# A change to a kernel

A Trainium2 kernel in Tile for eight cores. Each change is traced through the code before it is run; then its result is given, and at the end why.

## The inputs

From the reference program:

~~~python
D_MODEL = 2048
BATCH = 1
SEQ = 1024
DEPTH = 1
ATT_HEAD_DIM = D_MODEL // 16
ATT_HEADS = 8
ATT_KV_HEADS = 2
ATT_WIDTH = ATT_HEADS * ATT_HEAD_DIM
ATT_KV_WIDTH = ATT_KV_HEADS * ATT_HEAD_DIM
WINDOW = 128
ATT_BLOCK = 128
ROPE_THETA = 10000.0
M_HEADS = 4
M_V_DIM = D_MODEL // 8
M_QK_DIM = M_V_DIM // 2
M_WIDTH = M_HEADS * M_V_DIM
M_QK_WIDTH = M_HEADS * M_QK_DIM
M_CHUNK = 64
MIX_WIDTH = ATT_WIDTH + M_WIDTH
IN_SIZES = (ATT_WIDTH, ATT_KV_WIDTH, ATT_KV_WIDTH, M_QK_WIDTH, M_QK_WIDTH, M_WIDTH, M_WIDTH, 4 * M_HEADS)
IN_WIDTH = ATT_WIDTH + 2 * ATT_KV_WIDTH + 2 * M_QK_WIDTH + 2 * M_WIDTH + 4 * M_HEADS
N_EXPERTS = 16
EXPERT_FF = D_MODEL // 2
CAPACITY_FACTOR = 2
EPS = 1e-6
kernel_name = "hymba_style_swa_mlstm_ec_moe_encoder"
_drawn_inputs = setup_float32
def setup_float32(seed: int = 0) -> dict:
    key = jax.random.key(0)
    ks = jax.random.split(key, 16)
    f32 = jnp.float32
    nrm = lambda k, shape, scale: jax.random.normal(k, shape, f32) * scale
    f_bias = jnp.linspace(3.0, 6.0, M_HEADS, dtype=f32)
    gate_noise = nrm(ks[5], (DEPTH, 4, M_HEADS), 0.1)
    b_gates = gate_noise + jnp.stack([jnp.zeros((M_HEADS,), f32), jnp.zeros((M_HEADS,), f32), f_bias, f_bias])[None]
    return {
        "x": nrm(ks[0], (BATCH, SEQ, D_MODEL), 1.0),
        "c": nrm(ks[1], (BATCH, D_MODEL), 1.0),
        "w_ada": nrm(ks[2], (DEPTH, D_MODEL, 6 * D_MODEL), 0.5 * D_MODEL ** -0.5),
        "b_ada": nrm(ks[3], (DEPTH, 6 * D_MODEL), 0.01),
        "w_in": nrm(ks[4], (DEPTH, D_MODEL, IN_WIDTH), D_MODEL ** -0.5),
        "b_gates": b_gates,
        "q_gain": 1.0 + nrm(ks[6], (DEPTH, ATT_HEAD_DIM), 0.1),
        "k_gain": 1.0 + nrm(ks[7], (DEPTH, ATT_HEAD_DIM), 0.1),
        "sink": nrm(ks[8], (DEPTH, ATT_HEADS), 1.0),
        "m_gain": 1.0 + nrm(ks[9], (DEPTH, M_WIDTH), 0.1),
        "w_out": nrm(ks[10], (DEPTH, MIX_WIDTH, D_MODEL), MIX_WIDTH ** -0.5),
        "w_router": nrm(ks[11], (DEPTH, D_MODEL, N_EXPERTS), D_MODEL ** -0.5),
        "w_gate": nrm(ks[12], (DEPTH, N_EXPERTS, D_MODEL, EXPERT_FF), D_MODEL ** -0.5),
        "w_up": nrm(ks[13], (DEPTH, N_EXPERTS, D_MODEL, EXPERT_FF), D_MODEL ** -0.5),
        "w_down": nrm(ks[14], (DEPTH, N_EXPERTS, EXPERT_FF, D_MODEL), EXPERT_FF ** -0.5),
    }
def setup_float32(seed=0):
    import zlib
    import numpy as np
    out = dict(_drawn_inputs(seed))
    spreads = {}
    factors = {'b_ada': 5.603, 'q_gain': 8.0, 'k_gain': 8.0, 'sink': 8.0, 'm_gain': 4.556}
    for name, (base, spread) in spreads.items():
        noise = np.random.default_rng([zlib.crc32(name.encode()), seed]).standard_normal(out[name].shape)
        drawn = base * np.exp(spread * noise) if base else spread * noise
        out[name] = __import__('jax').numpy.asarray(drawn.astype(out[name].dtype))
    for name, factor in factors.items():
        out[name] = (out[name] * factor).astype(out[name].dtype)
    return out
def setup_inputs():
    return {k: jnp.asarray(v).astype(jnp.bfloat16) for k, v in setup_float32(0).items()}
~~~

## The kernel

This version passes the check below. Parts that the changes do not touch are left out, as marked.

~~~python
import numpy as np
import ml_dtypes
import concourse.bass as bass
from concourse import mybir
from concourse.libnrt import (
    TRN2_NUM_CORES_PER_NODE, PhysicalAddress, get_dma_mask_from_physical, logical_to_physical_core_id,
)
from concourse.kernels.custom_comms.mesh import tile_mesh_einops_device
F32 = mybir.dt.float32
BF = mybir.dt.bfloat16
AF = mybir.ActivationFunctionType
OP = mybir.AluOpType
AX = mybir.AxisListType
ALL = ("core_a", "core_b", "hbm")
GROUPS = [list(range(8))]
EPS = 1e-6
QS = 128.0 ** -0.5
NEG = -1.0e30
def input_shard_spec():
    return {
        "x": (None, ALL, None),
        "w_gate": (None, ALL, None, None),
        "w_up": (None, ALL, None, None),
        "w_down": (None, ALL, None, None),
    }
# ... lines 26 to 46 left out
def kernel(tc, ins, outs):
    nc = tc.nc
    V, S, G, PE, SP = nc.vector, nc.scalar, nc.gpsimd, nc.tensor, nc.sync
# ... lines 50 to 59 left out
    def coll(out, in_, pat, kind, stream):
        tile_mesh_einops_device(tc, out, in_, replica_groups=GROUPS, stream=stream, **{kind: pat})
# ... lines 62 to 93 left out
    h2all_d = nc.dram_tensor("h2all", [1024, 2048], BF)
    modsend_d = nc.dram_tensor("modsend", [1024], BF)
    modall_d = nc.dram_tensor("modall", [8 * 1024], BF)
# ... lines 97 to 99 left out
    ):
        KB = 1024
        def bt(shape, dt, off, name):
            return big.tile(shape, dt, offset=off, name=name)
        idb = cp.tile([128, 2, 128], BF, name="idb")
        ident, onesb = idb[:, 0, :], idb[:, 1, :]
        cf = cp.tile([128, 5, 128], F32, name="cf")
        iota = cp.tile([128, 1], F32, name="iota")
        mhalf = cp.tile([128, 4], F32, name="mhalf")
        V.memset(mhalf[:], -0.5)
        one1 = cp.tile([1, 1], F32, name="one1")
        V.memset(one1[:], 1.0)
        modT = cp.tile([128, 8, 4], F32, name="modT")
# ... lines 113 to 117 left out
        payp = tc.sbuf_pool(name="payp", bufs=1, side="right")
        paypool = payp.__enter__()
        payload = paypool.tile([128, 8, 258], BF, name="payload", tag="payload")
        cbc = tc.sbuf_pool(name="cb", bufs=1, side="right")
        cbp = cbc.__enter__()
        cg = cbp.tile([128, 8, 128], BF, name="cg")
        sg = cbp.tile([128, 8, 128], BF, name="sg")
        sink = cp.tile([128, 1], F32, name="sink")
        wr = cp.tile([128, 16, 16], BF, name="wr")
        ca32 = cp.tile([128, 16], F32, name="ca32")
        wgt = cbp.tile([128, 16, 16], BF, name="wgt")
        ca = cp.tile([128, 16], BF, name="ca")
        ppc = tc.psum_pool(name="pbp", bufs=1)
        pp = ppc.__enter__()
        def ps_mm():
            return pp.tile([128, 512], F32, tag="mm", name="mm", bufs=2)
        def ps_tr():
            return pp.tile([128, 1024], BF, tag="tr", name="tr", bufs=1)
        def ps_st(dt=F32):
            return pp.tile([128, 1024 if dt == F32 else 2048], dt, tag="st", name="st", bufs=1)
        def ps_pv():
            return pp.tile([128, 512], F32, tag="pv", name="pv", bufs=2)
        def after(dma, ev):
            tc.add_manual_dep(dma.ins, ev.ins.name,
                              mybir.DependencyInfo(mybir.DependencyClass.Sync, mybir.DependencyReason.DATA),
                              reason="prefetch pacing")
        def rstd(out, ssum, n):
            G.tensor_scalar(out, ssum, 1.0 / n, EPS, OP.mult, OP.add)
            G.tensor_tensor(out, out, mhalf[:, 0:out.shape[-1]], OP.pow)
        def ada(t, ps, h0=0, nh=2):
            for k in range(16):
                PE.matmul(ps, lhsT=ca[:, k:k + 1], rhs=t[:, k, h0:h0 + nh].rearrange("p c n -> p (c n)"),
                          start=(k == 0), stop=(k == 15))
# ... lines 151 to 157 left out
        bg = cbp.tile([128, 16], BF, name="bg")
        xo = cbp.tile([128, 16, 128], BF, name="xo")
        gsb = cbp.tile([128, 8, 16], F32, name="gsb")
        qks = cbp.tile([128, 1024], BF, name="qks")
        mqk = cbp.tile([128, 2, 1024], BF, name="mqk")
        rope1 = cbp.tile([128, 2, 64], F32, name="rope1")
        gk = cbp.tile([128, 128], BF, name="gk")
        mask = cbp.tile([128, 3, 128], F32, name="mask")
        sinkb = cp.tile([128, 1], BF, name="sinkb")
        mgain = cbp.tile([128, 128], BF, name="mgain")
        bav = b_ada.rearrange("o (c n) -> o c n", c=6)
        onec = onesb[0:1, 0:1]
        with tc.sbuf_pool(name="pa", bufs=1) as pa:
            x_sb = pa.tile([128, 2048], BF, name="x_sb")
            SP.dma_start(out=x_sb[:], in_=x_d[0])
            c_sb = pa.tile([128, 16], BF, name="c_sb")
# ... lines 174 to 177 left out
            ba = pa.tile([1, 2, 256], BF, name="ba")
            SP.dma_start(out=ba[:], in_=bav[:, 0:2, bass.ds(pid * 256, 256)])
            e1 = pa.tile([128, 16], F32, name="e1")
# ... lines 181 to 185 left out
            sq = pa.tile([128, 2048], BF, name="sq")
            ss = pa.tile([128, 1], F32, name="ss")
            S.activation(sq[:], x_sb[:], AF.Square, accum_out=ss[:])
            rr = pa.tile([128, 1], F32, name="rr")
            rstd(rr[:], ss[:], 2048)
            xn = pa.tile([128, 2048], BF, name="xn")
            for h in range(2):
                V.tensor_scalar_mul(xn[:, h * 1024:(h + 1) * 1024], x_sb[:, h * 1024:(h + 1) * 1024], rr[:])
            xsend = pa.tile([128, 16, 128], BF, name="xsend")
            mps = ps_pv()
            def ada_col(j):
                for k in range(16):
                    PE.matmul(mps[:, j:j + 1], lhsT=adat[0][:, k, j // 2, (j % 2) * 128:(j % 2 + 1) * 128], rhs=ca[:, k:k + 1],
                              start=(k == 0), stop=False)
                PE.matmul(mps[:, j:j + 1], lhsT=ba[0:1, j // 2, (j % 2) * 128:(j % 2 + 1) * 128], rhs=onec, start=False, stop=True)
            def spin(n, src):
                w = ps_mm()
                for _ in range(n):
                    PE.matmul(w[:, 0:256], lhsT=ident, rhs=src, start=True, stop=True)
# ... lines 205 to 211 left out
            msend = pa.tile([128, 4], F32, name="msend")
# ... lines 213 to 220 left out
            def mod(k):
                return modT[:, k // 2, 2 + k % 2:3 + k % 2], modT[:, k // 2, k % 2:k % 2 + 1]
# ... lines 223 to 227 left out
            rope = pa.tile([128, 2, 8, 64], F32, name="rope")
            gq = pa.tile([128, 128], BF, name="gq")
            def mod_x(ks):
                for k in ks:
                    sc_, sh_ = mod(k)
                    if k % 8 in (2, 5):
                        S.activation(xT[:, :, k, :], xT[:, :, k, :], AF.Identity, bias=sh_, scale=sc_)
                    else:
                        V.tensor_scalar(xT[:, :, k, :], xT[:, :, k, :], sc_, sh_, OP.mult, OP.add)
# ... lines 237 to 240 left out
            gown = pa.tile([128, 16], F32, name="gown")
# ... lines 242 to 257 left out
            def gate_chain():
                V.tensor_tensor(gsb[:], gsb[:], bg[:].rearrange("p (o f) -> p o f", o=1).to_broadcast([128, 8, 16]), OP.add)
                gt = cbp.tile([128, 4, 8], F32, name="gt")
# ... lines 261 to 263 left out
                ab = cbp.tile([128, 16], F32, name="ab")
# ... lines 265 to 267 left out
                lf = cbp.tile([128, 16], F32, name="lf")
                V.scalar_tensor_tensor(lf[:], fz, 0.0, ab[:], OP.min, OP.subtract)
                pre = cbp.tile([128, 16], F32, name="pre")
                V.memset(pre[:], 0.0)
                zer = cbp.tile([128, 8], F32, name="zer")
# ... lines 273 to 281 left out
                Fs = cbp.tile([128, 2, 8], F32, name="Fs")
                V.tensor_copy(Fs[:], Fp[:, 0:16].rearrange("p (d b) -> p d b", d=2))
                A = cbp.tile([128, 64], F32, name="A")
# ... lines 285 to 290 left out
                AT = cbp.tile([64, 128], F32, name="AT")
                V.tensor_copy(AT[:], atp[0:64, 0:128])
                R1 = cbp.tile([64, 128], F32, name="R1")
# ... lines 294 to 296 left out
                bm = cbp.tile([64, 1], F32, name="bm")
# ... lines 298 to 302 left out
                bmr = cbp.tile([1, 64], F32, name="bmr")
                V.tensor_copy(bmr[:], bmp[0:1, 0:64])
                px = cbp.tile([1, 64], F32, name="px")
# ... lines 306 to 311 left out
                pxc = cbp.tile([64, 1], F32, name="pxc")
                V.tensor_copy(pxc[:], pxp[0:64, 0:1])
                MR = cbp.tile([64, 128], F32, name="MR")
                V.tensor_scalar_max(MR[:], R1[:], pxc[:])
                yield
                NB = bt([128, 2, 8, 128], F32, 0, "NB")
# ... lines 318 to 328 left out
                thr = cbp.tile([128, 2, 8], F32, name="thr")
# ... lines 330 to 346 left out
            kvs = cbp.tile([128, 4, 128], BF, name="kvs")
            mv = cbp.tile([128, 8, 132], BF, name="mv")
# ... lines 349 to 351 left out
            def kv_mm():
                kvq["ps"] = pp.tile([128, 512], F32, tag="gv", name="kvp", bufs=1)
                for k in range(16):
                    PE.matmul(kvq["ps"][:], lhsT=xo[:, k, :], rhs=wkv[:, k, :], start=(k == 0), stop=(k == 15))
                    if k in (5, 11):
                        next(chain)
                ck = pa.tile([128, 2, 128], F32, name="ck")
                for h in range(2):
                    V.tensor_tensor(ck[:, 0, h * 64:(h + 1) * 64], rope1[:, 0], gk[:, h * 64:(h + 1) * 64], OP.mult)
                V.scalar_tensor_tensor(ck[:, 1, 0:64], rope1[:, 1], -1.0, gk[:, 64:128], OP.mult, OP.mult)
                V.tensor_tensor(ck[:, 1, 64:128], rope1[:, 1], gk[:, 0:64], OP.mult)
                kvq["ck"] = ck
            def kv_post():
                kvp, ck = kvq["ps"], kvq["ck"]
                ss2 = pa.tile([128, 2], F32, name="ss2k")
                kr = pa.tile([128, 2, 128], F32, name="kr")
                ktok = pa.tile([128, 2, 128], BF, name="ktok")
# ... lines 369 to 379 left out
            def kv_tail():
                tr = ps_tr()
                for z in range(2):
                    PE.transpose(tr[:, z * 128:(z + 1) * 128], kvq["ktok"][:, z, :], ident)
                V.tensor_copy(kvs[:, 0:2, :], tr[:, 0:256].rearrange("p (z t) -> p z t", z=2))
                coll(kvr[:], kvs[:], "R p z f -> S p R z f", "repeat", "kv")
# ... lines 386 to 395 left out
            gf = pa.tile([128, 2, 128], F32, name="gf")
# ... lines 397 to 400 left out
                gv = gf[:, 0, h * 64:(h + 1) * 64].rearrange("p (o f) -> p o f", o=1).to_broadcast([128, 8, 64])
                gw = gf[:, 1, (1 - h) * 64:(2 - h) * 64].rearrange("p (o f) -> p o f", o=1).to_broadcast([128, 8, 64])
                V.tensor_tensor(cg[:, :, h * 64:(h + 1) * 64], rope[:, 0], gv, OP.mult)
                V.tensor_tensor(sg[:, :, h * 64:(h + 1) * 64], rope[:, 1], gw, OP.mult)
        def pass2(b, ps, k0, k1):
            for k in range(k0, k1):
                ev = PE.matmul(ps[:, 0:384], lhsT=xT[:, b, k, :], rhs=wl[:, k, 128:512], start=(k == 0), stop=(k == 15))
            return ev
        wov = w_out.rearrange("(k p) n -> p k n", p=128)
        wg_v = [ins["w_gate"][0, e].rearrange("(k p) f -> p k f", p=128) for e in range(2)]
        wu_v = [ins["w_up"][0, e].rearrange("(k p) f -> p k f", p=128) for e in range(2)]
        wd_v = [ins["w_down"][0, e].rearrange("(k p) f -> p k f", p=128) for e in range(2)]
        def load_w(view, off, name, nk, nf, evs=()):
            if off is None:
                t = s4p.tile([128, nk, nf], BF, name=name, tag=name)
            else:
                t = bt([128, nk, nf], BF, off, name)
            for q in range(4):
                d = SP.dma_start(out=t[:, q * nk // 4:(q + 1) * nk // 4, :], in_=view[:, q * nk // 4:(q + 1) * nk // 4, :])
                if q < len(evs):
                    after(d, evs[q])
            return t
        with (
            tc.sbuf_pool(name="pb", bufs=1) as pb,
            tc.sbuf_pool(name="pb2", bufs=2) as pb2,
        ):
            adat.append(bt([128, 16, 2, 256], BF, O3 + 16 * KB, "ada1"))
            adat.append(bt([128, 16, 2, 256], BF, 48 * KB, "ada2"))
            kvl = pb.tile([128, 8, 2, 128], BF, name="kvl")
            W = pb.tile([128, 8, 9, 128], BF, name="W")
            sig = pb.tile([128, 8, 128], BF, name="sig")
            V.tensor_copy(sink[:], sinkb[:])
            mgh = pb.tile([128, 128], F32, name="mgh")
            V.tensor_scalar_mul(mgh[:], mgain[:], 0.5)
            qT = pb.tile([128, 1024], BF, name="qT")
            ssq = pb.tile([128, 8], F32, name="ssq")
            pre_chunks = []
            for c2 in (2, 1):
                for h in range(2):
                    pre_chunks.append((adat[c2][:, :, h, :], ada_v[:, :, c2 * 2 + h, bass.ds(pid * 256, 256)]))
            for c in (1, 2, 3, 4, 5, 6, 7):
                pre_chunks.append((c, wov[:, c * 2:c * 2 + 2, :]))
            def prefetch(ev, n=1):
                for _ in range(n):
                    if pre_chunks:
                        o_, i_ = pre_chunks.pop(0)
                        if isinstance(o_, int):
                            wo[o_] = bt([128, 2, 2048], BF, o_ * 8 * KB, f"wo{o_}")
                            o_ = wo[o_][:]
                        d = SP.dma_start(out=o_, in_=i_)
                        if ev is not None:
                            after(d, ev)
            br = pb.tile([1, 1024], BF, name="br")
            gvb = {}
            def gemv(c2, j0=0, j1=4):
                if not gvb:
                    gvb[0] = pp.tile([128, 512], F32, tag="gv", name="gv", bufs=1)
                for j in range(j0, j1):
                    o = gvb[0][:, (c2 - 1) * 4 + j:(c2 - 1) * 4 + j + 1]
                    for k in range(16):
                        PE.matmul(o, lhsT=adat[c2][:, k, j // 2, (j % 2) * 128:(j % 2 + 1) * 128], rhs=ca[:, k:k + 1],
                                  start=(k == 0), stop=False)
                    f = (c2 - 1) * 512 + j * 128
                    PE.matmul(o, lhsT=br[0:1, f:f + 128], rhs=onec, start=False, stop=True)
            def gemv_out():
                mc = pb.tile([128, 8], F32, name="mc")
                V.tensor_copy(mc[:], gvb[0][:, 0:8])
                mt = pp.tile([128, 512], F32, tag="gv", name="mt", bufs=1)
                PE.transpose(mt[0:8, 0:128], mc[:], cf[:, 0, :])
                mr = pb.tile([8, 128], BF, name="mr")
                S.copy(mr[:], mt[0:8, 0:128])
                SP.dma_start(out=modsend_d[:].rearrange("(j n) -> j n", j=8), in_=mr[:])
            def mlstm_d(j):
                D = pb2.tile([128, 9, 128], BF, name="D")
                if j > 0:
                    S.activation(D[:, 0:j, :], NB[:, 1, 0:j, :], AF.Exp, bias=A[:, 32 + j:33 + j], scale=-1.0)
                S.activation(D[:, j:8, :], NB[:, 0, j:8, :], AF.Exp, bias=A[:, j:j + 1], scale=-1.0)
                S.activation(D[:, 8, :], NB[:, 1, j, :], AF.Exp, bias=A[:, 32 + j:33 + j], scale=-1.0)
                G.affine_select(D[:, j, :], D[:, j, :], pattern=[[1, 128]], compare_op=OP.is_ge, fill=0.0, base=0,
                                channel_multiplier=-1)
                G.affine_select(D[:, 8, :], D[:, 8, :], pattern=[[-1, 128]], compare_op=OP.is_ge, fill=0.0, base=0,
                                channel_multiplier=1)
                return D
            def mlstm_st(j):
                st = ps_st()
                for h in range(2):
                    PE.matmul(st[:, h * 512:(h + 1) * 512], lhsT=mqk[:, 1, j * 128:(j + 1) * 128],
                              rhs=mqk[:, 0, h * 512:(h + 1) * 512], start=True, stop=True)
                return st
            def mlstm_w(j, st, D):
                V.scalar_tensor_tensor(W[:, j, 0:8, :], st[:].rearrange("p (b t) -> p b t", b=8), QS, D[:, 0:8, :], OP.mult, OP.mult)
                V.scalar_tensor_tensor(W[:, j, 8, :], st[:, j * 128:(j + 1) * 128], QS, D[:, 8, :], OP.mult, OP.mult)
            def post2(b, ps):
                ss1 = pb2.tile([128, 1], F32, name="ss1")
                junk = pb2.tile([128, 128], BF, name="junk")
                S.activation(junk[:], ps[:, 128:256], AF.Square, accum_out=ss1[:])
                S.copy(mv[:, b, 0:128], ps[:, 0:128])
                th = pb2.tile([128, 128], F32, name="th")
                ev = S.activation(th[:], ps[:, 256:384], AF.Tanh, scale=0.5)
                rstd(ss1[:], ss1[:], 128)
                return lambda: post2b(b, ps, ss1, th, ev)
            def post2b(b, ps, ss1, th, ev):
                r1 = pb2.tile([128, 128], F32, name="r1")
                r2 = pb2.tile([128, 128], F32, name="r2")
                rk = pb2.tile([128, 128], BF, name="rk")
                V.scalar_tensor_tensor(r1[:], ps[:, 128:256], ss1[:], cg[:, b, :], OP.mult, OP.mult)
                V.scalar_tensor_tensor(r2[:, 0:64], ps[:, 192:256], ss1[:], sg[:, b, 0:64], OP.mult, OP.mult)
                V.scalar_tensor_tensor(r2[:, 64:128], ps[:, 128:192], ss1[:], sg[:, b, 64:128], OP.mult, OP.mult)
                (V if b in (0, 1, 7) else G).tensor_tensor(rk[:], r1[:], r2[:], OP.add)
                V.scalar_tensor_tensor(sig[:, b, :], th[:], 1.0, mgh[:], OP.add, OP.mult)
                return rk, ev
            def q_tr(b, rk):
                tr = ps_tr()
                PE.transpose(tr[:, 0:128], rk[:], ident)
                V.tensor_copy(qT[:, b * 128:(b + 1) * 128], tr[:, 0:128])
            def span(n):
                lo, hi = max(n - 1, 0), min(n + 1, 7)
                return lo, hi - lo + 1
            def att_a1(n):
                lo, nk = span(n)
                L = nk * 128
                mo_ = lo - (n - 1)
                sp = ps_pv()
                for q in range(nk):
                    PE.matmul(sp[:, q * 128:(q + 1) * 128], lhsT=qT[:, n * 128:(n + 1) * 128], rhs=kvl[:, lo + q, 0, :],
                              start=True, stop=True)
                return sp
            def att_a2(n, sp):
                lo, nk = span(n)
                L = nk * 128
                mo_ = lo - (n - 1)
                sm = pb2.tile([128, 384], F32, name="sm")
                mx = pb2.tile([128, 1], F32, name="mx")
                V.tensor_tensor_reduce(sm[:, 0:L], sp[:, 0:L], mask[:, mo_:mo_ + nk, :].rearrange("p a b -> p (a b)"),
                                       1.0, sink[:], OP.add, OP.max, mx[:])
                V.tensor_scalar_mul(mx[:], mx[:], -1.0)
                P = pb2.tile([128, 384], BF, name="P")
                rs = pb2.tile([128, 2], F32, name="rs")
                def acts():
                    S.activation(P[:, 0:L], sm[:, 0:L], AF.Exp, bias=mx[:], accum_out=rs[:, 0:1])
                    S.activation(rs[:, 1:2], sink[:], AF.Exp, bias=mx[:])
                def fin():
                    ri = pb2.tile([128, 1], F32, name="ri")
                    V.tensor_tensor(ri[:], rs[:, 0:1], rs[:, 1:2], OP.add)
                    V.reciprocal(ri[:], ri[:])
                    fev[n] = V.tensor_scalar_mul(P[:, 0:L], P[:, 0:L], ri[:])
                    return P
                return acts, fin
            def att_b(n, P):
                lo, nk = span(n)
                L = nk * 128
                tr = ps_tr()
                for q in range(nk):
                    PE.transpose(tr[:, q * 128:(q + 1) * 128], P[:, q * 128:(q + 1) * 128], ident)
                PT = pb2.tile([128, 384], BF, name="PT")
                V.tensor_copy(PT[:, 0:L], tr[:, 0:L])
                return PT
            def att_c(n, PT):
                lo, nk = span(n)
                po = ps_pv()
                for q in range(nk):
                    PE.matmul(po[:, 0:128], lhsT=kvl[:, lo + q, 1, :], rhs=PT[:, q * 128:(q + 1) * 128],
                              start=(q == 0), stop=(q == nk - 1))
                return S.copy(payload[:, n, 0:128], po[:, 0:128])
            def o1(p):
                if p % 2 == 0:
                    t = ps_st()
                    pvs = [t[:, 0:512], t[:, 512:1024]]
                else:
                    pvs = [ps_mm()[:], ps_mm()[:]]
                ii = (2 * p, 2 * p + 1)
                for i, pv2 in zip(ii, pvs):
                    pf, pbk = pv2[:, 0:256], pv2[:, 256:512]
                    for j in range(i + 1):
                        PE.matmul(pf[:, 0:129], lhsT=W[:, j, i, :], rhs=mv[:, j, 0:129], start=(j == 0), stop=(j == i))
                    for j in range(i, 8):
                        PE.matmul(pbk[:, 0:129], lhsT=W[:, j, 8 if j == i else i, :], rhs=mv[:, j, 0:129], start=(j == i), stop=(j == 7))
                def fin():
                    dens = [pv2.rearrange("p (d f) -> p d f", d=2)[:, :, 128] for pv2 in pvs]
                    dns = [pb2.tile([128, 2], F32, name=f"dn{p % 2}") for _ in ii]
                    for z, i in enumerate(ii):
                        V.scalar_tensor_tensor(dns[z][:], dens[z], -1.0, thr[:, :, i], OP.mult, OP.max)
                    for z in range(2):
                        V.tensor_tensor(dns[z][:], dens[z], dns[z][:], OP.max)
                    for z in range(2):
                        V.reciprocal(dns[z][:], dns[z][:])
                    h1s = [pb2.tile([128, 128], F32, name=f"h1{p % 2}") for _ in ii]
                    for z in range(2):
                        ev = S.mul(h1s[z][:], pvs[z][:, 0:128], dns[z][:, 0:1])
                    osts[p] = (pvs, dns, h1s)
                    return ev
                return fin
            def o2(p):
                pvs, dns, h1s = osts[p]
                hms = [pb2.tile([128, 128], F32, name="r2" if p % 2 else "r1") for _ in range(2)]
                for z in range(2):
                    V.scalar_tensor_tensor(hms[z][:], pvs[z][:, 256:384], dns[z][:, 1:2], h1s[z][:], OP.mult, OP.add)
                hgs[p] = []
                for z in range(2):
                    i = 2 * p + z
                    junk2 = pb2.tile([128, 128], BF, name="junk")
                    S.activation(junk2[:], hms[z][:], AF.Square, accum_out=ssq[:, i:i + 1])
                    hg = pb2.tile([128, 128], BF, name=f"hg{p % 2}")
                    (V if p == 3 else G).tensor_tensor(hg[:], hms[z][:], sig[:, i, :], OP.mult)
                    hgs[p].append(hg)
            def o3(p):
                tr = ps_tr()
                for z in range(2):
                    PE.transpose(tr[:, z * 128:(z + 1) * 128], hgs[p][z][:], ident)
                return V.tensor_copy(payload[:, 2 * p:2 * p + 2, 128:256], tr[:, 0:256].rearrange("p (z t) -> p z t", z=2))
            fev = {}
            rks, Ps, PTs, hgs, sts, Ds, sps, pss, osts, obank = {}, {}, {}, {}, {}, {}, {}, {}, {}, {}
            def in_(n):
                return 0 <= n < 8
            for it in range(0, 8):
                pss[it] = ps_mm()
                ev = pass2(it, pss[it], 0, 8)
                if it == 0:
                    after(SP.dma_start(out=iota[:], in_=iota_d[:]), ev)
                    SP.dma_start(out=wr[:], in_=ins["w_router"][0].rearrange("(k p) e -> p k e", p=128))
                    SP.dma_start(out=mask[:], in_=mask_d[:])
                    SP.dma_start(out=br[:].rearrange("o (c n) -> o c n", c=4), in_=bav[:, 2:6, bass.ds(pid * 256, 256)])
                    prefetch(None, 2)
                    pass2(it, pss[it], 8, 16)
                    sts[0] = mlstm_st(0)
                    continue
                post = post2(it - 1, pss[it - 1])
                if it == 1:
                    Ds[0] = mlstm_d(0)
                if it == 2:
                    rks[1], ev = post()
                mlstm_w(it - 1, sts[it - 1], Ds[it - 1])
                if it == 1:
                    rks[0], ev = post()
                    V.tensor_copy(kvl[:], kvr[:].rearrange("p r (z h) f -> p r z h f", z=2)[:, :, :, bass.ds(kvh, 1), :]
                                  .rearrange("p r z o f -> p r z (o f)"))
                if it >= 3:
                    acts, fin = att_a2(it - 3, sps[it - 3])
                    acts()
                Ds[it] = mlstm_d(it)
                if it > 2:
                    rks[it - 1], ev = post()
                prefetch(ev, 2 if it in (1, 2, 3, 7) else 1 if it == 4 else 0)
                if it >= 4:
                    PTs[it - 4] = att_b(it - 4, Ps[it - 4])
                if it >= 3:
                    Ps[it - 3] = fin()
                if it == 2:
                    q_tr(0, rks[0])
                pass2(it, pss[it], 8, 16)
                sts[it] = mlstm_st(it)
                if it >= 2:
                    sps[it - 2] = att_a1(it - 2)
                if 3 <= it < 7:
                    gemv(2, it - 3, it - 2)
                if it == 7:
                    gemv(1, 0, 1)
                if it >= 2:
                    q_tr(it - 1, rks[it - 1])
                if it >= 4:
                    att_c(it - 4, PTs[it - 4])
            def spin_c(n, src):
                w = pp.tile([128, 512], F32, tag="gv", name="warm", bufs=1)
                for _ in range(n):
                    PE.matmul(w[:], lhsT=ident, rhs=src[:, 0:512], start=True, stop=True)
            post = post2(7, pss[7])
            mlstm_w(7, sts[7], Ds[7])
            acts5, fin5 = att_a2(5, sps[5])
            acts5()
            PTs[4] = att_b(4, Ps[4])
            gemv(1, 1, 4)
            rks[7], ev = post()
            sps[6] = att_a1(6)
            hot = ps_st()
            for _ in range(5):
                PE.matmul(hot[:, 0:512], lhsT=ident, rhs=qT[:, 0:512], start=True, stop=True)
            gemv_out()
            coll(modall_d[:], modsend_d[:], "R c -> S (R c)", "repeat", "m2")
            modb = bt([128, 3, 8, 256], BF, O3 + 16 * KB, "modb")
            x_sb = bt([128, 2048], BF, O3 + 28 * KB, "x_sb2")
            mod_v = modall_d[:].rearrange("(r c n) -> c r n", r=8, c=4)
            SP.dma_start(out=x_sb[:], in_=x_d[0])
            wo[0] = bt([128, 2, 2048], BF, 0, "wo0")
            after(SP.dma_start(out=wo[0][:, 0, :], in_=wov[:, 0, :]), ev)
            att_c(4, PTs[4])
            Ps[5] = fin5()
            q_tr(7, rks[7])
            for _ in range(2):
                PE.matmul(hot[:, 0:512], lhsT=ident, rhs=qT[:, 0:512], start=True, stop=True)
            acts6, fin6 = att_a2(6, sps[6])
            acts6()
            PTs[5] = att_b(5, Ps[5])
            sps[7] = att_a1(7)
            d0 = o1(0)
            acts7, fin7 = att_a2(7, sps[7])
            Ps[6] = fin6()
            acts7()
            after(SP.dma_start(out=wo[0][:, 1, :], in_=wov[:, 1, :]), fev[6])
            for c in (0, 2, 1):
                SP.dma_start(out=modb[:, c], in_=mod_v[c].partition_broadcast(128))
            d0()
            PTs[6] = att_b(6, Ps[6])
            Ps[7] = fin7()
            o2(0)
            d1 = o1(1)
            d1()
            att_c(5, PTs[5])
            PTs[7] = att_b(7, Ps[7])
            d2 = o1(2)
            o2(1)
            d2()
            att_c(6, PTs[6])
            d3 = o1(3)
            d3()
            o2(2)
            att_c(7, PTs[7])
            o3(0)
            o3(1)
            spin_c(2, qT)
            o2(3)
            spin_c(2, qT)
            o3(2)
            V.tensor_copy(payload[:, :, 256], ssq[:])
            V.tensor_tensor(payload[:, :, 257], ssq[:], payload[:, :, 256], OP.subtract)
            spin_c(2, qT)
            o3(3)
            spin_c(2, qT)
        ppc.__exit__(None, None, None)
        cbc.__exit__(None, None, None)
        s4c = tc.sbuf_pool(name="s4", bufs=1)
        s4p = s4c.__enter__()
        with (
            tc.sbuf_pool(name="pd", bufs=1) as pd,
            tc.psum_pool(name="pdp", bufs=1) as pp,
        ):
            def bank(dt=F32):
                return pp.tile([128, 512 if dt == F32 else 1024], dt, tag="bk", name="bk", bufs=4)
            tok = pd.tile([128, 1024], F32, name="tok")
            iota_i = G.iota(tok[:], [[1, 1024]], base=0, channel_multiplier=0, allow_small_or_imprecise_dtypes=True)
            gate = pd.tile([128, 2], F32, name="gate")
            idx = pd.tile([128, 2], mybir.dt.uint32, name="idx")
            g2 = pd.tile([128, 2, 128], BF, name="g2")
            mix = pd.tile([128, 8, 258], BF, name="mix", tag="C4")
            coll(mix[:], payload[:], "R p S f -> S p R f", "rearrange", "mix")
            mb = modb[:].rearrange("p c r n -> p c (r n)")
            sc2 = pd.tile([128, 2048], BF, name="sc2", tag="B4")
            V.tensor_scalar_add(sc2[:], mb[:, 2, :], 1.0)
            h2T = pd.tile([128, 16, 128], BF, name="h2T", tag="A4")
            def to_T(src, a, b):
                tp = bank(BF)
                for k in range(a // 128, b // 128):
                    PE.transpose(tp[:, k * 128 - a:(k + 1) * 128 - a], src[:, k * 128:(k + 1) * 128], ident)
                S.copy(h2T[:, a // 128:b // 128, :], tp[:, 0:b - a].rearrange("p (j t) -> p j t", t=128))
            def route(ps, a, b):
                for k in range(a // 128, b // 128):
                    PE.matmul(ps, lhsT=h2T[:, k, :], rhs=wr[:, k, :], start=(k == 0), stop=(k == 15))
            def spin(n):
                for _ in range(n):
                    ev = PE.matmul(warm, lhsT=ident, rhs=x_sb[:, 0:512], start=True, stop=True)
                return ev
            affT = pd.tile([128, 128], F32, name="affT")
            V.memset(affT[:], 0.0)
            lg_ps = pp.tile([128, 1024], F32, tag="rk", name="lg", bufs=2)
            c0_ps = pp.tile([128, 1024], F32, tag="rk", name="c0", bufs=2)
            warm = c0_ps[:, 512:1024]
            ev_w = spin(4)
            for m in range(4):
                to_T(mb[:, 1], m * 512, (m + 1) * 512)
            sq4 = pd.tile([128, 4], F32, name="sq4")
            sqm = pd.tile([128, 16], F32, name="sqm")
            ev_mix = V.tensor_copy(sqm[:].rearrange("p (s f) -> p s f", f=2), mix[:, :, 256:258])
            after(iota_i, ev_mix)
            V.tensor_reduce(sq4[:], sqm[:].rearrange("p (m g) -> p m g", m=4), AX.X, OP.add)
            rstd(sq4[:], sq4[:], 256)
            wg0 = load_w(wg_v[0], O2, "wg0", 16, 1024, [ev_w])
            wu0 = s4p.tile([128, 16, 1024], BF, name="wu0", tag="wu0")
            def load_wu0(k0, k1, ev=None):
                d = SP.dma_start(out=wu0[:, k0:k1, :], in_=wu_v[0][:, k0:k1, :])
                if ev is not None:
                    after(d, ev)
            for k in (0, 4, 8):
                load_wu0(k, k + 4)
            load_wu0(12, 15)
            dg = pd.tile([128, 4, 128], F32, name="dg", tag="equ0")
            for m in range(4):
                V.tensor_scalar_mul(dg[:, m, :], cf[:, 0, :], sq4[:, m:m + 1])
            ms = pd.tile([128, 8, 128], BF, name="ms", tag="equ1")
            ssd = pd.tile([128, 5], F32, name="ssd")
            junk = pd.tile([128, 512], BF, name="junkd", tag="ob", bufs=2)
            x1 = pd.tile([128, 2048], F32, name="x1", tag="x1")
            u = bt([128, 2048], BF, O3 + 8 * KB, "u")
            cols = [(0, 512), (512, 1024), (1024, 1536), (1536, 1792), (1792, 2048)]
            def proj(po, n, k0, k1):
                a, b = cols[n]
                for k in range(k0, k1):
                    lh = mix[:, k, 0:128] if k < 8 else ms[:, k - 8, :]
                    PE.matmul(po[:, 0:b - a], lhsT=lh, rhs=wo[k // 2][:, k % 2, a:b], start=(k == 0), stop=(k == 15))
            def evac(po, n):
                a, b = cols[n]
                tmp = pd.tile([128, 512], F32, name="tmp", tag="tmp", bufs=2)
                V.tensor_tensor(tmp[:, 0:b - a], po[:, 0:b - a], mb[:, 0, a:b], OP.mult)
                V.tensor_tensor(x1[:, a:b], tmp[:, 0:b - a], x_sb[:, a:b], OP.add)
                V.tensor_tensor(u[:, a:b], x1[:, a:b], sc2[:, a:b], OP.mult)
                S.activation(junk[:, 0:b - a], x1[:, a:b], AF.Square, accum_out=ssd[:, n:n + 1])
            po0, po1 = bank(), bank()
            proj(po0, 0, 0, 8)
            proj(po1, 1, 0, 8)
            rb = bank()
            PE.matmul(rb[:], lhsT=cf[:, 3, :], rhs=dg[:].rearrange("p m t -> p (m t)"), start=True, stop=True)
            for m in range(4):
                V.tensor_tensor(ms[:, 2 * m:2 * m + 2, :], mix[:, 2 * m:2 * m + 2, 128:256],
                                rb[:, m * 128:(m + 1) * 128].rearrange("p (o t) -> p o t", o=1).to_broadcast([128, 2, 128]), OP.mult)
            route(c0_ps[:, 0:16], 0, 2048)
            c0 = pd.tile([128, 16], F32, name="c0s")
            V.tensor_copy(c0[:], c0_ps[:, 0:16])
            po2 = bank()
            proj(po2, 2, 0, 8)
            proj(po0, 0, 8, 16)
            evac(po0, 0)
            proj(po1, 1, 8, 16)
            evac(po1, 1)
            proj(po2, 2, 8, 14)
            to_T(u, 0, 512)
            proj(po2, 2, 14, 16)
            evac(po2, 2)
            po3 = bank()
            proj(po3, 3, 0, 10)
            to_T(u, 512, 1024)
            route(lg_ps[:, 0:16], 0, 512)
            proj(po3, 3, 10, 16)
            evac(po3, 3)
            po4 = bank()
            proj(po4, 4, 0, 12)
            to_T(u, 1024, 1536)
            route(lg_ps[:, 0:16], 512, 1024)
            proj(po4, 4, 12, 16)
            to_T(u, 1536, 1792)
            evac(po4, 4)
            route(lg_ps[:, 0:16], 1024, 1792)
            spin(4)
            to_T(u, 1792, 2048)
            route(lg_ps[:, 0:16], 1792, 2048)
            r2 = pd.tile([128, 1], F32, name="r2d")
            V.tensor_reduce(r2[:], ssd[:], AX.X, OP.add)
            rstd(r2[:], r2[:], 2048)
            h2 = pd.tile([128, 2048], BF, name="h2", tag="h2")
            lg = pd.tile([128, 16], F32, name="lgs")
            V.scalar_tensor_tensor(lg[:], lg_ps[:, 0:16], r2[:], c0[:], OP.mult, OP.add)
            nm = pd.tile([128, 1], F32, name="nm")
            V.tensor_reduce(nm[:], lg[:], AX.X, OP.max, negate=True)
            tmp = pd.tile([128, 512], F32, name="tmp", tag="tmp", bufs=2)
            S.activation(tmp[:], u[:, 1536:2048], AF.Identity, scale=r2[:])
            G.tensor_tensor(h2[:, 1536:2048], tmp[:], mb[:, 1, 1536:2048], OP.add)
            aff = pd.tile([128, 16], F32, name="aff")
            rsum = pd.tile([128, 1], F32, name="rsum")
            S.activation(aff[:], lg[:], AF.Exp, bias=nm[:], accum_out=rsum[:])
            V.scalar_tensor_tensor(h2[:, 0:512], u[:, 0:512], r2[:], mb[:, 1, 0:512], OP.mult, OP.add)
            V.reciprocal(rsum[:], rsum[:])
            ev_a = V.tensor_scalar_mul(aff[:], aff[:], rsum[:])
            affr = pd.tile([128, 8, 2], F32, name="affr")
            coll(affr[:], aff[:].rearrange("p (s f) -> p s f", f=2), "R p S f -> S p R f", "rearrange", "aff")
            for n in (1, 2):
                sl = slice(n * 512, (n + 1) * 512)
                after(V.scalar_tensor_tensor(h2[:, sl], u[:, sl], r2[:], mb[:, 1, sl], OP.mult, OP.add), ev_a)
            coll(h2all_d[:].rearrange("(r p) d -> p r d", p=128), h2[:], "R p d -> S p R d", "repeat", "h2")
            wd0 = bt([128, 8, 2048], BF, O0, "wd0")
            def load_wd0(q0, q1, ev=None):
                for q in range(q0, q1):
                    d = SP.dma_start(out=wd0[:, q * 2:q * 2 + 2, :], in_=wd_v[0][:, q * 2:q * 2 + 2, :])
                    if ev is not None:
                        after(d, ev)
                        ev = None
            arows, eqs = [], []
            spin(9)
            at_ps = bank()
            PE.transpose(at_ps[0:16, 0:128], affr[:].rearrange("p b e -> p (b e)"), cf[:, 0, :])
            load_wu0(15, 16, V.tensor_copy(affT[0:16, :], at_ps[0:16, 0:128]))
            for e in range(2):
                arow = bt([128, 1024], F32, O3 + e * 4 * KB, f"arow{e}")
                for h in range(2):
                    ar = bank()
                    for q in range(4):
                        r = (h * 4 + q) * 2 + e
                        PE.matmul(ar[:, q * 128:(q + 1) * 128], lhsT=cf[:, 0, r:r + 1].to_broadcast([128, 128]), rhs=affT[:],
                                  start=True, stop=True)
                    S.copy(arow[:, h * 512:(h + 1) * 512], ar[:])
                equ = pd.tile([128, 8, 128], BF, name=f"equ{e}", tag=f"equ{e}")
                arows.append(arow)
                eqs.append(equ)
                if e == 0:
                    eq = pd.tile([128, 8, 128], F32, name="eq", tag="C4")
                    for b in range(8):
                        G.tensor_scalar(eq[:, b, :], arow[:, b * 128:(b + 1) * 128], affr[:, b, e:e + 1], None, OP.is_equal)
                    G.tensor_tensor(equ[:], eq[:], cf[:, 4:5, :].to_broadcast([128, 8, 128]), OP.mult)
            x1b = bt([128, 2048], BF, O3 + 28 * KB, "x1b")
            S.copy(x1b[:], x1[:])
            xeT = pd.tile([128, 2, 16, 128], BF, name="xeT", tag="x1")
            xrs = []
            fi = pd.tile([128, 2], F32, name="fi")
            fi2 = pd.tile([128, 2], F32, name="fi2")
            rks_ = {}
            def rank(e, b0, b1):
                if b0 == 0:
                    rks_[e] = pp.tile([128, 1024], F32, tag="rk", name="rk_ps", bufs=2)
                rk_ps, arow = rks_[e], arows[e]
                for b in range(b0, b1):
                    gi = e * 8 + b
                    Gm = bt([128, 1024], BF, O3 + 12 * KB + (gi % 8) * 2 * KB, f"Gm{gi}")
                    a = affr[:, b, e:e + 1]
                    ev = V.tensor_scalar(Gm[:, 0:(b + 1) * 128], arow[:, 0:(b + 1) * 128], a, None, OP.is_lt)
                    if b < 7:
                        V.tensor_scalar(Gm[:, (b + 1) * 128:], arow[:, (b + 1) * 128:], a, None, OP.is_le)
                    for h in range(2):
                        PE.matmul(rk_ps[:, h * 512:(h + 1) * 512], lhsT=onesb, rhs=Gm[:, h * 512:(h + 1) * 512],
                                  start=(b == 0), stop=False)
                if b1 < 8:
                    return ev
                if e == 1:
                    for b in range(8):
                        V.scalar_tensor_tensor(eqs[1][:, b, :], arow[:, b * 128:(b + 1) * 128], affr[:, b, 1:2], cf[:, 4, :],
                                               OP.is_equal, OP.mult)
                for h in range(2):
                    PE.matmul(rk_ps[:, h * 512:(h + 1) * 512], lhsT=onesb,
                              rhs=eqs[e][:, h * 4:(h + 1) * 4, :].rearrange("p b t -> p (b t)"), start=False, stop=True)
                jk = bt([128, 1024], F32, O3 + 8 * KB, f"jk{e}")
                V.scalar_tensor_tensor(jk[:], rk_ps[:], iota[:], tok[:], OP.is_equal, OP.mult, accum_out=fi[:, e:e + 1])
                V.tensor_copy(idx[:, e:e + 1], fi[:, e:e + 1])
                xr = pd.tile([128, 2048], BF, name=f"xr{e}", tag="A4" if e == 0 else "B4")
                G.indirect_dma_start(out=xr[:], out_offset=None, in_=h2all_d[:],
                                     in_offset=bass.IndirectOffsetOnAxis(ap=idx[:, e:e + 1], axis=0))
                xrs.append(xr)
            def gates(e):
                jk2 = bt([128, 1024], F32, O3 + 8 * KB, f"jk2{e}")
                V.scalar_tensor_tensor(jk2[:], rks_[e][:], iota[:], arows[e][:], OP.is_equal, OP.mult, accum_out=gate[:, e:e + 1])
            def xe_tr(e):
                if e == 0:
                    chunks = [(bank(BF)[:], 0, 4), (bank(BF)[:], 4, 8), (bank(BF)[:], 8, 16)]
                else:
                    t = pp.tile([128, 2048], BF, tag="rk", name="xt", bufs=2)
                    chunks = [(t[:, 0:1024], 0, 8), (t[:, 1024:2048], 8, 16)]
                for tp, k0, k1 in chunks:
                    for k in range(k0, k1):
                        PE.transpose(tp[:, (k - k0) * 128:(k - k0 + 1) * 128], xrs[e][:, k * 128:(k + 1) * 128], ident)
                for tp, k0, k1 in chunks:
                    S.copy(xeT[:, e, k0:k1, :], tp[:, 0:(k1 - k0) * 128].rearrange("p (j c) -> p j c", c=128))
            hts = pd.tile([128, 2, 8, 128], BF, name="hts", tag="h2")
            def gate_up(e, wg, wu, mid=None, tail=None):
                gb, ub = [bank(), bank()], [bank(), bank()]
                for bk_, w in ((gb, wg), (ub, wu)):
# ... lines 950 to 952 left out
                    if bk_ is gb:
                        if mid is not None:
                            mid()
                        sls = [pd.tile([128, 512], F32, name="sl_", tag="tmp", bufs=2) for _ in range(2)]
# ... lines 957 to 960 left out
                hid = pd.tile([128, 1024], BF, name="hid", tag="equ0")
# ... lines 962 to 969 left out
            def a2a_half(dst, src, h, stream):
                coll(dst[:, h], src[:, h * 1024:(h + 1) * 1024].rearrange("p (s c) -> p s c", s=8), "R p S c -> S p R c",
                     "rearrange", f"{stream}{h}")
            def down(e, wd):
                yt = pd.tile([128, 2048], BF, name="yt", tag="A4" if e == 0 else "B4")
                yr = pd.tile([128, 2, 8, 128], BF, name="yr0", tag="C4") if e == 0 else bt([128, 2, 8, 128], BF, O0, "yr1")
                pds = {}
                def dmm(n, k0, k1):
                    if k0 == 0:
                        pds[n] = bank()
                    for k in range(k0, k1):
                        PE.matmul(pds[n][:], lhsT=hts[:, e, k, :], rhs=wd[:, k, n * 512:(n + 1) * 512], start=(k == 0), stop=(k == 7))
# ... lines 982 to 1002 left out
            idxA = pd.tile([128, 8, 2], F32, name="idxA")
            x1s = paypool.tile([128, 8, 258], BF, name="x1s", tag="payload")[:].rearrange("p a b -> p (a b)")[:, 0:2048] \
# ... lines 1005 to 1010 left out
            def load_wg1(q0, q1, ev=None):
                for q in range(q0, q1):
                    d = SP.dma_start(out=wg1[:, q * 4:q * 4 + 4, :], in_=wg_v[1][:, q * 4:q * 4 + 4, :])
                    if ev is not None:
                        after(d, ev)
                        ev = None
            load_wg1(0, 1)
            def mid0():
                rank(1, 5, 8)
                gates(0)
                ev = V.tensor_copy(fi2[:], fi[:])
                gates(1)
                load_wg1(1, 4, ev)
                coll(idxA[:], fi2[:], "R p f -> S p R f", "repeat", "idx")
# ... lines 1025 to 1027 left out
            selA = s4p.tile([128, 8, 2, 1024], BF, name="selA", tag="wu0")
# ... lines 1029 to 1037 left out
            def acc(h, b):
                if b % 4 == 0 and h == 0 or b >= 4 and h == 1:
                    cbs[h, b] = pp.tile([128, 8, 128], F32, tag="rk", name=f"cb{h}{b}", bufs=2)
                else:
                    cbs[h, b] = bank()[:].rearrange("p (z c) -> p z c", z=4)
                combine(0, h, b, b + 2)
            def combine(e, h, b0, b1):
                for blk in range(b0, b1):
                    for r in range(8):
                        PE.matmul(cbs[h, b0][:, blk - b0, :], lhsT=selA[:, r, e, blk * 128:(blk + 1) * 128], rhs=yrs[e][:, h, r, :],
                                  start=(e == 0 and r == 0 and blk == b0), stop=(e == 1 and r == 7 and blk == b1 - 1))
# ... lines 1049 to 1055 left out
            def finish(h, b0, b1):
# ... lines 1057 to 1059 left out
                tmp = pd.tile([128, 512], F32, name="tmp", tag="tmp", bufs=2)
                tv = tmp[:, 0:n * 128].rearrange("p (z c) -> p z c", z=n)
                V.tensor_tensor(tv, cbs[h, b0][:, 0:n, :], g2[:, h:h + 1, :].to_broadcast([128, n, 128]), OP.mult)
                ob = pd.tile([128, 4, 128], BF, name="ob", tag="ob", bufs=2)
# ... lines 1064 to 1081 left out
~~~

## The check

Each version is built for the chip and then run in the instruction-level simulator with its race detector on. The run must end, and the outputs must be finite and agree with the reference within bounds. A version can fail by a data race, a semaphore race, a deadlock, NaN or inf, wrong values, a read of memory that it has not written, or a refusal by the build. The simulator fills memory that was never written with NaN and refuses most reads of bytes that still belong to an earlier tile. Tile gives a tile its slot at its first write; tiles of one tag take their slots in the order in which the code first writes them, while other ready work may be reordered; a deadlock over slots is found when the kernel is built.

## Change 1, to the kernel above

~~~diff
--- before.py
+++ after.py
@@ -600,7 +600,7 @@
                     i = 2 * p + z
                     junk2 = pb2.tile([128, 128], BF, name="junk")
                     S.activation(junk2[:], hms[z][:], AF.Square, accum_out=ssq[:, i:i + 1])
-                    hg = pb2.tile([128, 128], BF, name=f"hg{p % 2}")
+                    hg = pb2.tile([128, 128], BF, name=f"hg{p}")
                     (V if p == 3 else G).tensor_tensor(hg[:], hms[z][:], sig[:, i, :], OP.mult)
                     hgs[p].append(hg)
             def o3(p):
@@ -714,17 +714,15 @@
             d3()
             o2(2)
             att_c(7, PTs[7])
+            o2(3)
             o3(0)
             o3(1)
             spin_c(2, qT)
-            o2(3)
-            spin_c(2, qT)
             o3(2)
+            o3(3)
             V.tensor_copy(payload[:, :, 256], ssq[:])
             V.tensor_tensor(payload[:, :, 257], ssq[:], payload[:, :, 256], OP.subtract)
-            spin_c(2, qT)
-            o3(3)
-            spin_c(2, qT)
+            spin_c(3, qT)
         ppc.__exit__(None, None, None)
         cbc.__exit__(None, None, None)
         s4c = tc.sbuf_pool(name="s4", bufs=1)
~~~

### Trace

1. Hunk 1: the tile name in `o2` goes from `hg{p % 2}` to `hg{p}`. Pool `pb2` (bufs=2) now has tags hg0 to hg3 in place of hg0 and hg1. Hunk 2: `o2(3)` moves ahead of `o3(0)`. `o3(3)` moves ahead of the two `payload` copies of `ssq`. The spins after the first become one `spin_c(3, qT)`. PSUM tags touched are mm (read), tr and gv; `payload` columns 128 to 257 are written.

2. Slots of hg. Each `o2(p)` makes two tiles [128,128] BF, one per z, under its own tag with two slots, so all eight tiles can live at once. With the old name, `o2(3)` ahead of `o3(1)` would have asked for the hg1 slots that the later `PE.transpose(..., hgs[p][z][:], ident)` of `o3(1)` still had to read. Under the new names p=3 takes hg3, which nothing used before. No slot wait points forward.

3. Do the other tags in `o2(3)` wait on something later? `hms` uses r2 for p odd. The previous holders are the two tiles of `o2(1)`, whose readers are the Square activation and `G.tensor_tensor`, both inside `o2(1)`. Tag junk is written by each Square and read by none. Neither tag needs an `o3` call.

4. Inputs of `o2(3)`. `osts[3]` is set by `d3()`, which still precedes it. `pvs` are the two mm banks written by `o1(3)`; `dns` are dn1 and `h1s` are h11. The dn1 and h11 slots of p=1 were last read in `o2(1)`, before `d3`. The vector instruction reads one PSUM tensor, `pvs[z][:, 256:384]`, with h1s in SBUF, so its operands are unchanged. Tile orders it after the matmuls and `S.mul`.

5. Engine order: could the vector queue now block the PE in a circle? `o2(3)` on V needs `o1(3)` on PE and `S.mul` from `d3`. All are coded before the first `o3`, and none needs an `o3` evacuation. The scalar Square of `o2(3)` follows the `S.copy` of `att_c(7)`, which needs PE work on `PTs[7]`, already evacuated. The chain runs one way.

6. Tag tr has one slot. `o3(0)`, `o3(1)`, `o3(2)`, `o3(3)` each transpose two 128-column blocks, then `V.tensor_copy` to `payload[:, 2 * p:2 * p + 2, 128:256]` releases the bank. Before `o3(0)` the holder is `att_b(7)`'s tr, copied to PT. For p=3 the rows are 6 and 7, and `hgs[3]` is already written.

7. `ssq`: columns 0 to 7 are filled by p=0..3, z=0,1. The copy to column 256 still follows `o2(3)` in code, so all eight accumulations precede it. Column 257 subtracts the rounded column 256 from the same `ssq`. The disjoint columns written by `o3(3)` do not alter either value. `coll(mix[:], payload[:], ...)` still comes after all of these.

8. Spins. `spin_c` allocates tag gv (one bank), each matmul start and stop, 512 fp32 columns. Nothing reads `warm`, so three matmuls instead of three further pairs change only timing. The first allocation follows `mt`, whose reader is `S.copy(mr[:], ...)`. The removed spins hold no wait that other code uses, since Tile derives waits from accesses.

9. Space: two more tags × 2 slots × 256 B = 1024 B per partition. Does it fit? Rounding tiles up to 32 B, the visible ones with `pb2` open are: `cp` 3968, `payload` 4128, `cbp` 23936, `pb` 29504, `pb2` 18304 before and 19328 after. That gives 79840 and then 80864 B. `big` is opened in omitted lines; offsets such as O3 + 28 KB plus a 4 KB `x1b` suggest 128 KiB if O3 is 96 KB. The Trainium skill's SBUF figure of about 208 KiB usable would then leave 81920 B, or 1056 B spare. The size of `big` and any tiles in omitted lines (`gate_chain` among them) remain unconfirmed, so this is a narrow fit rather than a proof.

10. Weighing: order, slots and data all close. The riskiest access is `o2(3)` writing hg while the p=1 tiles await transposition, and `name=f"hg{p}"` closes it. The residual risk is a no-space refusal over 1 KiB, which the visible sum does not produce. The forecast is a pass.

Verdict before the run: it passes the check (chance of passing: 85 in 100).

### Result

The version passed the check.

## Why change 1 passed

A near version deadlocked:

~~~text
concourse.bass_interp.DeadlockException: Deadlock detected!
Tile x1s_2137 (needed by I-2142, InstRemoteDMABroadcastHostgenTriggerAnt from custom_comms/mesh.py::135) is waiting for a slot of tag 'payload' of pool 'payp' (bufs=1); all of that tag's slots are held by payload_121.
Tile tr_1654 (needed by I-1655, InstMatmult from kernel.py::609) is waiting for a slot of tag 'tr' (without tag= or offset=, a tile's tag is its name) of pool 'pbp' (bufs=1); all of that tag's slots are held by tr_1650.
[cut]
~~~

From that version to this one:

~~~diff
--- before.py
+++ after.py
@@ -601,5 +601,5 @@
                     junk2 = pb2.tile([128, 128], BF, name="junk")
                     S.activation(junk2[:], hms[z][:], AF.Square, accum_out=ssq[:, i:i + 1])
-                    hg = pb2.tile([128, 128], BF, name=f"hg{p % 2}")
+                    hg = pb2.tile([128, 128], BF, name=f"hg{p}")
                     (V if p == 3 else G).tensor_tensor(hg[:], hms[z][:], sig[:, i, :], OP.mult)
                     hgs[p].append(hg)
~~~

`o2(3)` now runs before `o3(0)` and `o3(1)`, so its two hg tiles are written while the two of `o2(1)` still await the transposes of `o3(1)`. `name=f"hg{p}"` keeps this right: the name is the tag, `pb2` gives each tag two slots, and hg3 has no earlier holder.

With `hg{p % 2}` both calls share hg1. For p == 3 the multiply is on V and needs the slots of `o2(1)`. Those are freed by `PE.transpose(tr[:, z * 128:(z + 1) * 128], hgs[p][z][:], ident)` in `o3(1)`. That transpose needs the single tr slot, held until the `V.tensor_copy` of `o3(0)`, which is coded behind the multiply on V. The circle is closed.

The message prints part of it: I-1655 wants tr_1654 while tr_1650 holds the tag. Likely these are `o3(1)` and `o3(0)`; the hg1 wait lies in the cut part, if printed. x1s_2137 waiting on payload_121 is likely a consequence, since the payload is never completed.

In the kernel before the change, `o2(3)` stood after `o3(1)`, which protected hg1. There `o2(2)` already reused hg0 ahead of `o3(0)`, but its multiply is on G, so it did not hold back the `V.tensor_copy` of `o3(0)`. The rule of slots per tag in code order comes from the check's text and the message. That the copy of `o3(0)` stays behind the blocked multiply on V is read from the tr slot that the message shows still held.

On a chip. No chip run of this version is shown, and a pass in the simulator leaves that open.

The trace in hindsight. The forecast was right. Step 2 decided it: four tags with two slots hold all eight tiles, and the old name would have set `o2(3)` against `o3(1)`. The near run bears that out. Step 6 names the one-slot tr tag, but no step spells out the near version's circle through the `V.tensor_copy` of `o3(0)`.

The sums in step 9 recount to 79840 and 80864 B, 1056 B below 81920. That limit rested on a guessed 128 KiB for `big`, and the sums leave out any tiles in omitted lines; the pass settles that the kernel fits, not the guessed size.

To carry over. When a producer is moved ahead of the consumer of an earlier tile of its tag, count the live tiles against the tag's slots, and follow the release through any single-slot PSUM tag whose evacuation queues behind the moved producer on its own engine.
